# A change to a kernel

A Trainium2 kernel in Tile. Each change is traced through the code before it is run; then its result is given, and at the end why.

## The inputs

From the reference program:

~~~python
D_MODEL = 1024
BATCH = 1
SEQ = 1024
DEPTH = 1
HEAD_DIM = 64
ATTN_HEADS = 8
ATTN_WIDTH = ATTN_HEADS * HEAD_DIM
ROPE_DIM = HEAD_DIM // 4
ROPE_THETA = 500000.0
DILATED_PATTERNS = ((128, 1), (512, 4), (2048, 16))
HG_HEADS = 4
HG_EXPAND = 128
HG_VDIM = 128
HG_KDIM = HG_HEADS * HG_EXPAND
HG_WIDTH = HG_HEADS * HG_VDIM
HG_CHUNK = 64
MIX_WIDTH = ATTN_WIDTH + HG_WIDTH
IN_SIZES = (ATTN_WIDTH, ATTN_WIDTH, ATTN_WIDTH, HG_KDIM, HG_KDIM, HG_WIDTH, HG_WIDTH)
IN_COLS = sum(IN_SIZES)
D_FF = 2816
EPS = 1e-6
NEG_INF = -1e30
kernel_name = 'hymba_longnet_hgrn2_macaron_block'
_drawn_inputs = setup_inputs
def setup_inputs(seed: int = 0) -> dict:
    key = jax.random.key(seed)
    ks = jax.random.split(key, 20)
    f32 = jnp.float32
    def nrm(k, shape, fan_in):
        return jax.random.normal(k, shape, f32) * (fan_in ** -0.5)
    def gain(k, shape):
        return 1.0 + 0.02 * jax.random.normal(k, shape, f32)
    return {
        'x': jax.random.normal(ks[0], (BATCH, SEQ, D_MODEL), f32),
        'ffn1_norm': gain(ks[1], (DEPTH, D_MODEL)),
        'ffn1_w1': nrm(ks[2], (DEPTH, D_MODEL, D_FF), D_MODEL),
        'ffn1_w3': nrm(ks[3], (DEPTH, D_MODEL, D_FF), D_MODEL),
        'ffn1_w2': nrm(ks[4], (DEPTH, D_FF, D_MODEL), D_FF),
        'mix_norm': gain(ks[5], (DEPTH, D_MODEL)),
        'w_in': nrm(ks[6], (DEPTH, D_MODEL, IN_COLS), D_MODEL),
        'q_norm': gain(ks[7], (DEPTH, HEAD_DIM)),
        'k_norm': gain(ks[8], (DEPTH, HEAD_DIM)),
        'hg_lb_logits': 0.1 * jax.random.normal(ks[9], (DEPTH + 1, HG_KDIM), f32),
        'hg_out_norm': gain(ks[10], (DEPTH, HG_VDIM)),
        'w_out': nrm(ks[11], (DEPTH, MIX_WIDTH, D_MODEL), MIX_WIDTH),
        'ffn2_norm': gain(ks[12], (DEPTH, D_MODEL)),
        'ffn2_w1': nrm(ks[13], (DEPTH, D_MODEL, D_FF), D_MODEL),
        'ffn2_w3': nrm(ks[14], (DEPTH, D_MODEL, D_FF), D_MODEL),
        'ffn2_w2': nrm(ks[15], (DEPTH, D_FF, D_MODEL), D_FF),
    }
def setup_inputs(seed=0):
    import zlib
    import numpy as np
    out = dict(_drawn_inputs(seed))
    spreads = {}
    factors = {'ffn1_norm': 5.018,
     'mix_norm': 3.17,
     'q_norm': 8.0,
     'k_norm': 8.0,
     'hg_out_norm': 6.46,
     'ffn2_norm': 7.812}
    for name, (base, spread) in spreads.items():
        noise = np.random.default_rng([zlib.crc32(name.encode()), seed]).standard_normal(out[name].shape)
        drawn = base * np.exp(spread * noise) if base else spread * noise
        out[name] = __import__('jax').numpy.asarray(drawn.astype(out[name].dtype))
    for name, factor in factors.items():
        out[name] = (out[name] * factor).astype(out[name].dtype)
    return out
~~~

## The kernel

This version passes the check below. Parts that the changes do not touch are left out, as marked.

~~~python
from contextlib import ExitStack
import numpy as np
import concourse.bass as bass
import concourse.tile as tile
from concourse import mybir
from concourse.masks import make_identity
from concourse._compat import with_exitstack
F32 = mybir.dt.float32
F32R = mybir.dt.float32r
I32 = mybir.dt.int32
BF16 = mybir.dt.bfloat16
AF = mybir.ActivationFunctionType
ALU = mybir.AluOpType
AX = mybir.AxisListType
PSUM = bass.MemoryType.PSUM
DRAM = bass.MemoryType.DRAM
P = 128
S = 1024
D = 1024
FF = 2816
NT = S // P
KT = D // P
FT = FF // P
HD = 64
NPAIR = 4
HG = 4
SEQ = "aosacaasacabcaca"
# ... lines 28 to 34 stand in the diff
NCH = S // CH
EPS = 1e-6
BIG = 1e30
PATTERNS = ((128, 1), (512, 4), (2048, 16))
@with_exitstack
def hymba_kernel(ctx: ExitStack, tc: tile.TileContext, a, out, stop=None):
    nc = tc.nc
    mm = nc.tensor.matmul
    cst = ctx.enter_context(tc.tile_pool(name="cst", bufs=1))
    ident = cst.tile([P, P], F32, name="ident")
    make_identity(nc, ident)
    nhalf = cst.tile([P, 8], F32, name="nhalf")
    nc.vector.memset(nhalf, -0.5)
    eps_t = cst.tile([P, 1], F32, name="eps_t")
# ... lines 49 to 55 stand in the diff
        nc.scalar.copy(rhi, src)
# ... lines 57 to 72 stand in the diff
        for g in range(2):
            pt = ps.tile([P, 4, P], F32, tag=tag, name=f"pt{t}_{g}", bufs=bufs)
            for k in range(4):
                nc.tensor.transpose(pt[:, k, :], xn[:, (4 * g + k) * P:(4 * g + k + 1) * P], ident)
            res.append(pt)
        return res
    def load_gain(name, wk):
# ... lines 80 to 89 stand in the diff
            return wk.tile([P, 512], F32, tag="tmp", name=f"{n}_{t}", bufs=4)
        p1, p2 = [flat(p) for p in transposed(t, xn, ps, tag, bufs)]
        if t < 4:
            split(unit(0, 0), unit(0, 1), p1)
            split(unit(1, 0), unit(1, 1), p2)
            return
        t1, t2, t3, t4 = (tmp(f"t{i}") for i in range(4))
        nc.vector.tensor_sub(t1, p1, val(0, 0))
        nc.gpsimd.tensor_sub(t1, t1, val(0, 1))
        x12 = t3
        nc.scalar.copy(x12, p1)
        nc.vector.tensor_sub(t3, p2, x12)
        split(unit(2, 0), unit(2, 1), p2)
        nc.vector.tensor_sub(t2, p2, t1)
        split(unit(5, 0), unit(5, 1), t3, nc.gpsimd)
        split(unit(3, 0), unit(3, 1), t1, TEng(nc))
        split(unit(4, 0), unit(4, 1), t2)
        nc.gpsimd.tensor_sub(t4, val(1, 0), t2)
        nc.gpsimd.tensor_add(t4, t4, val(1, 1))
        split(unit(6, 0), unit(6, 1), t4)
    def hidden(i, cb, wa, wb, wc, ps, nraw=4):
        w13 = a[f"ffn{i + 1}_w13"]
        raws, first, gates = {}, {}, {}
        def load(fp, wi, c):
            r = wa.tile([P, KT, P], F32, tag="raw", name=f"raw{fp}_{wi}_{c}", bufs=nraw)
            nc.sync.dma_start(r, w13[2 * fp + c, wi])
            raws[fp, wi, c] = flat(r[:, 0:4, :]), flat(r[:, 4:8, :])
        def parts(src):
            w = wa.tile([P, 2, 512], F32R, tag="w", name="wparts", bufs=4)
            split(w[:, 0, :], w[:, 1, :], src)
            return w
        def product(bank, w, c, start):
# ... lines 122 to 128 stand in the diff
        def out(fp, wi, r, c, ap, res):
            if wi == 0:
                nc.scalar.activation(res, ap, AF.Silu)
                gates[fp, r, c] = res
# ... lines 133 to 139 stand in the diff
            bank = ps.tile([P, 4, P], F32, tag="y", name=f"ba{fp}_{wi}", bufs=6)
            product(bank, parts(a11), 0, True)
            c1 = half(f"c1{fp}_{wi}")
            nc.scalar.copy(c1, flat(bank))
            first[fp, wi] = bank, c1
            return a12, bank
        def early2(fp, wi, a12, bank):
            product(bank, parts(a12), 1, False)
            out(fp, wi, 0, 0, flat(bank), half(f"u{fp}", "u", 2) if wi == 0 else None)
        prepared = {}
        def prepare(fp, wi):
            load(fp, wi, 1)
            (a11, a12), (a21, a22) = raws[fp, wi, 0], raws.pop((fp, wi, 1))
            s1, s2, s3, s4 = (wc.tile([P, 512], F32, tag="s", name=f"s{j}", bufs=4) for j in range(4))
            nc.gpsimd.tensor_add(s1, a21, a22)
            nc.gpsimd.tensor_sub(s2, s1, a11)
            nc.gpsimd.tensor_sub(s3, a11, a21)
            nc.gpsimd.tensor_sub(s4, a12, s2)
            prepared[fp, wi] = a22, s1, s2, s3, s4
        def late(fp, wi, a12=None):
            if (fp, wi) not in prepared:
                prepare(fp, wi)
            bank, c1 = first.pop((fp, wi))
            a22, s1, s2, s3, s4 = prepared.pop((fp, wi))
            bb = ps.tile([P, 4, P], F32, tag="y", name=f"bb{fp}_{wi}", bufs=6)
            bc = ps.tile([P, 4, P], F32, tag="y", name=f"bc{fp}_{wi}", bufs=6)
            u2, u3 = half(f"u2{fp}_{wi}"), half(f"u3{fp}_{wi}")
            product(bb, parts(s2), 4, True)
            nc.vector.tensor_add(u2, flat(bb), c1)
            if a12 is not None:
                early2(fp, wi, *a12)
            product(bb, parts(s3), 5, False)
            nc.vector.tensor_add(u3, flat(bb), c1)
            product(bc, parts(s1), 3, True)
            nc.vector.tensor_add(u3, flat(bc), u3)
            out(fp, wi, 1, 1, u3, u3)
            product(bb, parts(a22), 6, False)
            nc.vector.tensor_add(c1, flat(bb), c1)
            out(fp, wi, 1, 0, c1, c1)
            product(bc, parts(s4), 2, False)
            nc.vector.tensor_add(u2, flat(bc), u2)
            out(fp, wi, 0, 1, u2, u2)
        begun = {}
        def ahead(steps):
            for what, fp, wi in steps:
                if what == 1:
                    begun[fp, wi] = early(fp, wi)
                elif what == 2:
                    early2(fp, wi, *begun[fp, wi])
                else:
                    prepare(fp, wi)
        def rest():
            for fp in range(FT // 2):
                for wi in range(2):
                    if (fp, wi) in begun:
                        late(fp, wi)
# ... lines 196 to 238 stand in the diff
        with tc.manual_schedule(engines=ORDERED1):
            xn = {}
            for t in range(NT + 1):
# ... lines 242 to 281 stand in the diff
    mixA = mp.tile([P, NPAIR, S], F32, name="mixA")
    mc = mx.enter_context(ExitStack())
    mp = mc.enter_context(tc.tile_pool(name="mixc", bufs=1, side="right", reuse_waits="tile"))
    gn = mp.tile([P, 4, HD], F32, name="gn")
    nc.scalar.dma_start(gn[:, 0:2, :], a["q_norm"])
    nc.scalar.dma_start(gn[:, 2:4, :], a["k_norm"])
# ... lines 288 to 301 stand in the diff
    lm = mp.tile([P, HG], F32, name="lm")
    nc.vector.tensor_tensor(lm, lg[:, 0, :], lg[:, 1, :], op=ALU.max)
    for i in range(2):
        nc.vector.tensor_sub(lg[:, i, :], lg[:, i, :], lm)
    nc.scalar.activation(lg, lg, AF.Exp)
    nc.vector.tensor_add(lm, lg[:, 0, :], lg[:, 1, :])
    nc.vector.reciprocal(lm, lm)
    nc.vector.tensor_mul(lb[:, 0, :], lg[:, 0, :], lm)
    nc.vector.tensor_scalar(lb[:, 1, :], lb[:, 0, :], -1.0, 1.0, op0=ALU.mult, op1=ALU.add)
    ww = mc.enter_context(tc.tile_pool(name="ww", bufs=1, side="right", reuse_waits="tile"))
    with ExitStack() as st:
        hp = st.enter_context(tc.tile_pool(name="hg", bufs=2, side="right", reuse_waits="tile"))
        ps = st.enter_context(tc.tile_pool(name="psh", bufs=2, space=PSUM, reuse_waits="tile"))
# ... lines 315 to 317 left out
        fst = hp.tile([P, S], F32, name="fst", bufs=1)
        nc.gpsimd.memset(fst, 0.0)
        zero = hp.tile([P, P], F32, name="zero", bufs=1)
        nc.gpsimd.memset(zero, 0.0)
        def project(j):
            u = [ps.tile([P, 512], F32, tag="pj", name=f"pj{j}_{h}", bufs=3) for h in range(2)]
            w = []
            for c in range(2):
# ... lines 326 to 336 stand in the diff
            return hp.tile([P, S], F32, tag=n, name=n, bufs=bufs)
        nat = 0
        for h in range(HG):
            uf, uq, ui, ug = (slice(0, 0),) * 4
            uf = project(4 * h)
            f = wide("f", 1)
            for c in range(2):
                nc.scalar.activation(f[:, c * 512:c * 512 + 512], uf[c], AF.Sigmoid)
            nc.vector.tensor_scalar(f, f, lb[:, 1, h:h + 1], lb[:, 0, h:h + 1], op0=ALU.mult, op1=ALU.add)
            kd = wide("kd")
            nc.vector.tensor_scalar(kd, f, -1.0, 1.0, op0=ALU.mult, op1=ALU.add)
# ... lines 348 to 351 left out
            nc.vector.tensor_tensor_scan(FP, f, fst, 0.0, op0=ALU.mult, op1=ALU.add)
# ... lines 353 to 358 left out
            nc.vector.tensor_tensor(ke.rearrange("p (n c) -> p n c", c=CH), kd.rearrange("p (n c) -> p n c", c=CH),
                                    fl.unsqueeze(2).broadcast_to([P, NCH, CH]), op=ALU.mult)
            uq = project(4 * h + 1)
            qd = wide("qd")
            for c in range(2):
                cs = slice(c * 512, c * 512 + 512)
                nc.vector.tensor_mul(qd[:, cs], uq[c], FP[:, cs])
            ui = project(4 * h + 2)
            vt = wide("vt", 1)
            for c in range(2):
                nc.scalar.copy(vt[:, c * 512:c * 512 + 512], ui[c])
            v = hp.tile([P, NT, P], F32, tag="v", name=f"v{h}")
            kt = hp.tile([P, NT, P], F32, tag="kt", name=f"kt{h}")
            for src, dst in ((vt, v), (ke, kt)):
                for g in range(2):
                    pt = ps.tile([P, 4, P], F32, tag="m", name=f"hpt{h}_{g}", bufs=3)
                    for k in range(4):
                        c = 4 * g + k
                        nc.tensor.transpose(pt[:, k, :], src[:, c * P:(c + 1) * P], ident)
                    nc.scalar.copy(dst[:, 4 * g:4 * g + 4, :], pt)
            ug = project(4 * h + 3)
            for c in range(2):
                nc.scalar.activation(mixR[:, h, c * 512:c * 512 + 512], ug[c], AF.Silu)
            state = zero
            for half in range(2):
                R = ps.tile([P, 4, P], F32, tag="R", name=f"R{h}_{half}")
                for q in range(4):
                    t = 4 * half + q
                    tsl = slice(t * P, (t + 1) * P)
                    am = attm[nat % 3]
                    nat += 1
                    pa = ps.tile([P, P], F32, tag="m", name=f"pa{h}_{t}", bufs=3)
                    mm(pa, kd[:, tsl], qd[:, tsl], start=True, stop=True)
                    nc.vector.copy_predicated(am, tril, pa)
                    mm(R[:, q, :], v[:, t, :], am, start=True, stop=False, skip_group_check=True)
                    for c in range(2):
                        n = 2 * t + c
                        csl = slice(n * CH, n * CH + CH)
                        rows = slice(c * CH, c * CH + CH)
                        mm(R[:, q, c * CH:c * CH + CH], state, qd[:, csl], start=False, stop=(c == 1),
                           skip_group_check=True)
                        if n < NCH - 1:
                            pu = ps.tile([P, P], F32, tag="m", name=f"pu{h}_{n}", bufs=3)
                            mm(pu, kt[rows, t, :], v[rows, t, :], start=True, stop=True)
                            ns = hp.tile([P, P], F32, tag="st", name=f"st{h}_{n}", bufs=3)
                            nc.vector.scalar_tensor_tensor(ns, state, fl[:, n:n + 1], pu, op0=ALU.mult, op1=ALU.add)
                            state = ns
                sq = hp.tile([P, 512], F32, tag="sq", name=f"sq{h}_{half}", bufs=1)
                nc.scalar.activation(sq, R, AF.Square)
                pss = ps.tile([P, 512], F32, tag="m", name=f"pss{h}_{half}", bufs=3)
                mm(pss, ones, sq, start=True, stop=True)
                rs = hp.tile([P, 512], F32, tag="rs", name=f"rs{h}_{half}", bufs=1)
                nc.scalar.activation(rs, pss, AF.Sqrt, scale=1.0 / P, bias=eps_t)
                nc.vector.reciprocal(rs, rs)
                nc.vector.tensor_mul(rs, R.rearrange("p a b -> p (a b)"), rs)
                m = mixR[:, h, half * 512:half * 512 + 512]
                nc.vector.scalar_tensor_tensor(m, rs, won, m, op0=ALU.mult, op1=ALU.mult)
    with ExitStack() as st:
        ap = st.enter_context(tc.tile_pool(name="at", bufs=2, side="right", reuse_waits="tile"))
        ps = st.enter_context(tc.tile_pool(name="psa", bufs=2, space=PSUM, reuse_waits="tile"))
        wt, kv, qs, prob = {}, {}, {}, {}
        def weights(pr):
            for k in range(0, KT, 2):
                raw = ww.tile([P, 2, 384], F32, tag="raw", name=f"araw{pr}_{k}", bufs=3)
                nc.sync.dma_start(raw, a["w_at"][pr, :, k:k + 2, :])
                w = ww.tile([P, 2, 2, 384], F32R, tag="w", name=f"aw{pr}_{k}", bufs=4)
# ... lines 425 to 437 stand in the diff
            if t % 4 == 0:
                kk = ap.tile([P, 2, 2, 512], F32R, tag="kk", name=f"kk{pr}_{t}", bufs=3)
                V = ap.tile([P, 4, 2, HD + 1], F32, tag="V", name=f"V{pr}_{t}", bufs=3)
                nc.gpsimd.memset(V[:, :, :, HD:HD + 1], 1.0)
                kv[pr, t // 4] = kk, V
            V = kv[pr, t // 4][1]
            sq = ap.tile([P, 256], F32, tag="sq", name=f"asq{pr}_{t}")
            nc.scalar.activation(sq, pj[:, 0:256], AF.Square)
            qk = ap.tile([P, 4, HD], F32, tag="qk", name=f"qk{pr}_{t}")
            nc.vector.tensor_tensor(qk, pj[:, 0:256].rearrange("p (g d) -> p g d", g=4), gn, op=ALU.mult)
            nc.scalar.copy(V[:, t % 4, :, 0:HD], pj[:, 256:384].rearrange("p (h d) -> p h d", h=2))
            ss = ap.tile([P, 4], F32, tag="ss", name=f"ass{pr}_{t}")
            nc.vector.tensor_reduce(out=ss, in_=sq.rearrange("p (g d) -> p g d", g=4), op=ALU.add, axis=AX.X)
            nc.vector.tensor_scalar(ss, ss, 1.0 / HD, EPS, op0=ALU.mult, op1=ALU.add)
# ... lines 452 to 460 left out
            nc.gpsimd.tensor_tensor(out=rst, in0=ss, in1=nhalf[:, 0:4], op=ALU.pow)
            qk2 = ap.tile([P, 4, 2, HD], F32, tag="qk2", name=f"qk2{pr}_{t}")
            nc.vector.tensor_tensor(qk2, qk.unsqueeze(2).broadcast_to([P, 4, 2, HD]),
                                    rst.unsqueeze(2).unsqueeze(3).broadcast_to([P, 4, 2, HD]), op=ALU.mult)
            qs[pr, t] = qk2
        def stage_b(pr, t):
            kk = kv[pr, t // 4][0]
            csl = slice((t % 4) * P, (t % 4 + 1) * P)
            qk2 = qs.pop((pr, t))
            pt = ps.tile([P, 4, P], F32, tag="tr", name=f"apt{pr}_{t}")
            for g in range(4):
                nc.tensor.transpose(pt[:, g, :], qk2[:, g, :, :].rearrange("p a d -> p (a d)"), ident)
            qHL = ap.tile([P, 2, P], F32R, tag="qHL", name=f"qHL{pr}_{t}", bufs=3)
            nc.scalar.copy(qHL, pt[:, 0:2, :])
            nc.vector.tensor_sub(qHL[HD:P], pt[HD:P, 0:2, :], qHL[HD:P].bitcast(F32))
            split(kk[:, 0, :, csl], kk[:, 1, :, csl], pt[:, 2:4, :])
            qs[pr, t] = qHL
            yield
        def stage_s(pr, t):
            qHL = qs.pop((pr, t))
            nk = (t + 1) * P
            for h in range(2):
                pr_ = ap.tile([P, S], F32, tag="p", name=f"p{pr}_{t}_{h}", bufs=4)
# ... lines 484 to 495 left out
                nc.scalar.activation(pr_[:, :nk], pr_[:, :nk], AF.Exp, bias=nm[:, 0:1], scale=-1.0)
                prob[pr, t, h] = pr_
                yield
        def stage_c(pr, t):
            pTs = []
            for h in range(2):
                pr_ = prob.pop((pr, t, h))
                pT = ap.tile([P, NT, P], F32, tag="pT", name=f"pT{pr}_{t}_{h}")
                for j0 in range(0, t + 1, 4):
                    j1 = min(t + 1, j0 + 4)
                    pp = ps.tile([P, 4, P], F32, tag="tr", name=f"pp{pr}_{t}_{h}_{j0}")
# ... lines 507 to 510 left out
                    else:
                        nc.scalar.copy(pT[:, j0:j1, :], pp[:, :j1 - j0, :])
                pTs.append(pT)
                yield
            po = ps.tile([P, 2, HD + 1], F32, tag="o", name=f"po{pr}_{t}", bufs=1)
            for h in range(2):
                for j in range(t + 1):
                    mm(po[:, h, :], pTs[h][:, j, :], kv[pr, j // 4][1][:, j % 4, h, :], start=(j == 0), stop=(j == t))
                if h == 0:
                    yield
# ... lines 521 to 523 left out
            nc.vector.tensor_tensor(ao, po[:, :, 0:HD], rc.unsqueeze(2).broadcast_to([P, 2, HD]), op=ALU.mult)
            yield
            pt = ps.tile([P, 4, P], F32, tag="tr", name=f"aot{pr}_{t}")
            nc.tensor.transpose(pt[:, 0, :], ao.rearrange("p h d -> p (h d)"), ident)
            nc.scalar.copy(mixA[:, pr, t * P:(t + 1) * P], pt[:, 0, :])
        def go(g, n=1):
            for _ in range(n):
                if g is not None:
                    next(g, None)
        steps = [(pr, t) for pr in range(NPAIR) for t in range(NT)]
        weights(0)
        gc = None
        with tc.manual_schedule(engines=ORDERED):
            for i in range(len(steps) + 4):
                old = gc
                ga = stage_a(*steps[i]) if i < len(steps) else None
                gs = stage_s(*steps[i - 2]) if 2 <= i < len(steps) + 2 else None
# ... lines 541 to 567 stand in the diff
        wa = pool("f2a", st=s4, side="right")
        s5 = ctx.enter_context(ExitStack())
        ps = pool("pso", st=s5, space=PSUM)
        ahead, rest = hidden(1, cb, wa, wb, wc, ps)
        wk = pool("n2", st=st, side="right")
        order = [4, 5, 6, 7, 0, 1, 2, 3]
        g3 = load_gain("ffn2_norm", wk)
        for n, g in enumerate(groups):
# ... lines 576 to 582 stand in the diff
                    split(wo[hf][:, 0, :], wo[hf][:, 1, :], raw[:, hf * 512:hf * 512 + 512])
                for t in g:
                    for l, j in ((0, 0), (0, 1), (1, 0)):
                        for hf in range(2):
# ... lines 587 to 618 stand in the diff
        r = [w[0].reshape(KT, P, FT, P).transpose(2, 1, 0, 3) for w in (w1, w3)]
        return c(np.stack(r, axis=1))
    def row(v):
        return c(np.broadcast_to(v.reshape(1, -1), (P, v.size)))
    win = i["w_in"][0].reshape(KT, P, 7, 4, P)
    heads = np.stack([win[:, :, s] for s in (4, 3, 5, 6)], axis=3)
    pairs = np.stack([win[:, :, s] for s in (0, 1, 2)], axis=3)
    d = {
        "x": c(i["x"].reshape(NT, P, D)),
        "ffn1_w13": w13(i["ffn1_w1"], i["ffn1_w3"]),
        "ffn2_w13": w13(i["ffn2_w1"], i["ffn2_w3"]),
        "ffn1_w2": c(i["ffn1_w2"].reshape(FT, P, D)),
        "ffn2_w2": c(i["ffn2_w2"].reshape(FT, P, D)),
        "w_hg": c(heads.transpose(2, 3, 1, 0, 4).reshape(16, P, KT, P)),
        "w_at": c(pairs.transpose(2, 1, 0, 3, 4).reshape(NPAIR, P, KT, 384)),
        "w_out": c(i["w_out"].reshape(KT, P, D)),
        "ffn1_norm": row(i["ffn1_norm"]),
        "mix_norm": row(i["mix_norm"]),
# ... lines 637 to 643 left out
    ang = (np.arange(S, dtype=np.float32)[:, None] * inv[None, :]).astype(np.float64)
    co, si = np.cos(ang), np.sin(ang)
    tab = np.stack([np.concatenate([co, co], 1), np.concatenate([-si, si], 1)], 1).astype(np.float32)
    d["rope"] = c(tab.reshape(NT, P, 2, 16).transpose(1, 0, 2, 3))
    dist = (S - P) + np.arange(P)[:, None] - np.arange(S)[None, :]
    times = sum(((dist >= 0) & (dist <= w) & (dist % dl == 0)).astype(np.int64) for w, dl in PATTERNS)
    d["maskn"] = np.where(times > 0, -np.log(np.maximum(times, 1)), BIG).astype(np.float32)
# ... lines 651 to 653 left out
def kernel(**inputs):
# ... lines 655 to 662 left out
    out = nc.dram_tensor("out_x", (NT, P, D), F32, kind="ExternalOutput").ap()
# ... lines 664 to 667 left out
~~~

## The check

Each version is built for the chip and then run in the instruction-level simulator with its race detector on. The run must end, and the outputs must be finite and agree with the reference within bounds. A version can fail by a data race, a semaphore race, a deadlock, NaN or inf, wrong values, a read of memory that it has not written, or a refusal by the build. The simulator fills memory that was never written with NaN and refuses most reads of bytes that still belong to an earlier tile. Tile gives a tile its slot at its first write; tiles of one tag take their slots in the order in which the code first writes them, while other ready work may be reordered; a deadlock over slots is found when the kernel is built. The race detector takes semaphore waits and drains, with what follows from them, as order. Queue order serves between TensorE's matmuls and transposes, except in the row-tile case below; on another engine it does not order a compute instruction's write after an earlier compute instruction's read, whatever the distance. It also counts as data races, when nothing orders them, two engines on one PSUM bank and 32-partition quadrant, reads included; two matmuls from different row tiles of one tiling mode into one bank and quadrant; and two Pool instructions in which different Q7 cores both read or both write the same 16 partitions, the cores being counted from each operand's start partition. A wait on an engine's compute instruction covers its earlier compute instructions. Most reads of SBUF or PSUM bytes last written under another tensor's name are refused, padding included.

## Change 1, to the kernel above

~~~diff
--- before.py
+++ after.py
@@ -28,7 +28,20 @@
 AHEAD1 = {5: [(1, 0, 0)], 6: [(1, 0, 1), (2, 0, 0)], 7: [(1, 1, 0), (2, 0, 1), (3, 0, 0), (1, 1, 1), (2, 1, 0), (2, 1, 1)]}
 AHEAD2 = {6: [(1, 0, 0)], 7: [(1, 0, 1), (2, 0, 0), (3, 0, 0), (2, 0, 1)]}
 TEng = lambda nc: nc.vector
-XNP = ()
+TAKE = (((0, 1), (1, 1), (2, 1)), ((0, 0), (1, 0), (2, 0), (3, 1)), ((3, 0), (4, 1), (5, 1), (4, 0), (6, 1)),
+        ((7, 1), (5, 0), (6, 0), (7, 0)))
+CHUNKS = (2, 3, 3, 3)
+PLACE = [(c, k) for c, n in enumerate(CHUNKS) for k in range(n)]
+NRAW = (4, 4)
+BPOOL = ()
+WORK = (2, 2, 1)
+EQ = 1
+TLAST = 4
+HPOOL = (0, 1)
+XADD = {(1, 1): 0, (1, 2): 1, (2, 1): 2, (2, 2): 3}
+HOFF = (200,200,200,200,1,1,1,1)
+TRP = (('y', 6),)
+ORDEREDY = {mybir.EngineType.PE, mybir.EngineType.DVE, mybir.EngineType.Activation, mybir.EngineType.Pool}
 ORDERED1 = {mybir.EngineType.PE}
 ORDERED = {mybir.EngineType.PE}
 CH = 64
@@ -49,7 +62,8 @@
     nc.vector.memset(eps_t, EPS)
     dram = ctx.enter_context(tc.tile_pool(name="dram", bufs=1, space=DRAM))
     xs = [[dram.tile([P, D], F32, name=f"xs{i}_{t}") for t in range(NT)] for i in range(2)]
-    gd = [[[dram.tile([P, 512], F32, name=f"gd{i}_{f}_{j}") for j in range(2)] for f in range(FT)] for i in range(2)]
+    gd = [[[dram.tile([P, 2, 2 * n, 256], F32, name=f"gd{i}_{c}_{j}") for j in range(2)] for c, n in enumerate(CHUNKS)]
+          for i in range(2)]
     def pool(name, bufs=1, st=ctx, **kw):
         return st.enter_context(tc.tile_pool(name=name, bufs=bufs, reuse_waits="tile", **kw))
     def split(rhi, rlo, src, eng=None):
@@ -57,16 +71,18 @@
         (eng or nc.vector).tensor_sub(rlo, src, rhi.bitcast(F32))
     def flat(x):
         return x.rearrange("p a b -> p (a b)")
-    def normed(t, x_t, gain_bc, wk, bufs=2, eng=None):
-        junk = wk.tile([P, D], BF16, tag="junk", name=f"junk{t}")
+    def rms(t, x_t, junk, wk, eps=EPS):
         ss = wk.tile([P, 1], F32, tag="ss", name=f"ss{t}", bufs=2)
         nc.scalar.activation(junk, x_t, AF.Square, accum_out=ss)
         ms = wk.tile([P, 1], F32, tag="ms", name=f"ms{t}", bufs=2)
-        nc.vector.tensor_scalar(ms, ss, 1.0 / D, EPS, op0=ALU.mult, op1=ALU.add)
+        nc.vector.tensor_scalar(ms, ss, 1.0 / D, eps, op0=ALU.mult, op1=ALU.add)
         rstd = wk.tile([P, 1], F32, tag="rstd", name=f"rstd{t}", bufs=2)
         nc.gpsimd.tensor_tensor(out=rstd, in0=ms, in1=nhalf[:, 0:1], op=ALU.pow)
+        return rstd
+    def normed(t, x_t, gain_bc, wk, bufs=2, eps=EPS):
+        rstd = rms(t, x_t, wk.tile([P, D], BF16, tag="junk", name=f"junk{t}"), wk, eps)
         xn = wk.tile([P, D], F32, tag="x", name=f"xn{t}", bufs=bufs)
-        (eng or nc.vector).scalar_tensor_tensor(xn, x_t, rstd, gain_bc, op0=ALU.mult, op1=ALU.mult)
+        nc.vector.scalar_tensor_tensor(xn, x_t, rstd, gain_bc, op0=ALU.mult, op1=ALU.mult)
         return xn
     def transposed(t, xn, ps, tag, bufs):
         res = []
@@ -80,10 +96,12 @@
         g = wk.tile([P, D], F32, tag="gain", name=f"gain_{name}")
         nc.scalar.dma_start(g, a[name])
         return g
+    def operands(pl, order):
+        return {c: pl.tile([P, 4, 2, 512], F32R, name=f"cb{c}") for c in order}
     def token_side(t, xn, cb, wk, ps, tag, bufs):
         s = t % 4
         def unit(c, j):
-            return cb[:, s, 2 * c + j, :]
+            return cb[c][:, s, j, :]
         def val(c, j):
             return unit(c, j).bitcast(F32)
         def tmp(n):
@@ -122,7 +140,7 @@
             for k in range(4):
                 ks = slice(k * P, k * P + P)
                 for wj, bj in ((0, 0), (0, 1), (1, 0)):
-                    mm(bank, w[:, wj, ks], cb[:, :, 2 * c + bj, ks], start=(start and k == 0 and (wj, bj) == (0, 0)),
+                    mm(bank, w[:, wj, ks], cb[c][:, :, bj, ks], start=(start and k == 0 and (wj, bj) == (0, 0)),
                        stop=(k == 3 and wj == 1), skip_group_check=True)
         def half(n, tag="c", bufs=8):
             return wb.tile([P, 512], F32, tag=tag, name=n, bufs=bufs)
@@ -133,7 +151,8 @@
                 return
             g = gates.pop((fp, r, c))
             (nc.vector if (r, c) in ((0, 0), (1, 1)) else nc.gpsimd).tensor_mul(g, g, ap)
-            nc.scalar.dma_start(gd[i][2 * fp + r][c], g)
+            ch, k = PLACE[fp]
+            nc.scalar.dma_start(gd[i][ch][c][:, :, 2 * k + r, :], g.rearrange("p (a b) -> p a b", a=2))
         def early(fp, wi):
             load(fp, wi, 0)
             a11, a12 = raws[fp, wi, 0]
@@ -196,43 +215,181 @@
                     else:
                         late(fp, wi, early(fp, wi))
         return ahead, rest
-    def back(i, ya, yb, ps, finish):
-        later = []
-        for hh in range(2):
-            py = [[ps.tile([P, 512], F32, tag="y", name=f"py{hh}_{q}_{hf}", bufs=8) for hf in range(2)] for q in range(4)]
-            for f in range(FT):
-                yp, n = (ya, 1) if (hh, f) == (0, 0) else (yb, 3)
-                raw = yp.tile([P, 512], F32, tag="graw", name=f"graw{f}", bufs=n)
-                nc.sync.dma_start(raw, gd[i][f][hh])
-                raw2 = yp.tile([P, D], F32, tag="raw", name=f"raw2{f}", bufs=n)
-                nc.sync.dma_start(raw2, a[f"ffn{i + 1}_w2"][f])
-                g = yp.tile([P, 2, 512], F32R, tag="g", name=f"g{f}", bufs=n)
-                split(g[:, 0, :], g[:, 1, :], raw)
-                w = yp.tile([P, 2, D], F32R, tag="w2", name=f"w2{f}", bufs=n)
-                split(w[:, 0, :], w[:, 1, :], raw2)
-                for q in range(4):
-                    for n, (gj, wj) in enumerate(((0, 0), (0, 1), (1, 0))):
+    ORDER = (0, 4, 1, 5, 3, 6, 2)
+    def staging(i, sg):
+        def load(ch):
+            n, f0 = CHUNKS[ch], 2 * sum(CHUNKS[:ch])
+            b = {}
+            for d, e in ((0, 0), (1, 0), (1, 1), (0, 1)):
+                b[e, d] = sg.tile([P, 3, 512], F32, tag=f"b{e}{d}", name=f"b{e}{d}_{ch}")[:, 0:n, :]
+                nc.sync.dma_start(b[e, d], a[f"ffn{i + 1}_w2"][f0 + e:f0 + 2 * n:2, :, d * 512:d * 512 + 512]
+                                  .rearrange("k p d -> p k d"))
+            return b
+        return load
+    def back(i, b, load, sg, wa, wb, wc, so, ac, ps, plus, last, finish):
+        acc = {t: ac.tile([P, D], F32, name=f"acc{i}_{t}") for t in reversed(range(NT))}
+        nch = len(CHUNKS)
+        todo, early = [], []
+        def work(n):
+            for _ in range(n):
+                if todo:
+                    todo.pop(0)()
+        def prep(ch, b):
+            n = CHUNKS[ch]
+            (b11, b12), (b21, b22) = (b[0, 0], b[0, 1]), (b[1, 0], b[1, 1])
+            o = {}
+            t2 = sg.tile([P, 3, 512], F32, tag="t2", name=f"t2_{ch}")[:, 0:n, :]
+            def first(k):
+                def go():
+                    nc.gpsimd.tensor_sub(b12[:, k, :], b22[:, k, :], b12[:, k, :])
+                    nc.gpsimd.tensor_add(t2[:, k, :], b12[:, k, :], b11[:, k, :])
+                return go
+            early.extend(first(k) for k in range(n))
+            src = {0: b11, 4: t2, 1: b21, 5: b12, 3: b11, 6: b21, 2: b22}
+            def step(c):
+                o[c] = so.tile([P, 3, 2, 512], F32R, tag=f"o{c}", name=f"o{c}_{ch}")
+                def piece(k):
+                    def go():
+                        split(o[c][:, k, 0, :], o[c][:, k, 1, :], src[c][:, k, :],
+                              nc.gpsimd if (c, k) in BPOOL else None)
+                        if c == 0:
+                            nc.gpsimd.tensor_sub(b11[:, k, :], b22[:, k, :], t2[:, k, :])
+                        elif c == 1:
+                            nc.gpsimd.tensor_sub(b21[:, k, :], b21[:, k, :], t2[:, k, :])
+                    return go
+                todo.extend(piece(k) for k in range(n))
+            return o, step
+        def sums(ch, q):
+            n = CHUNKS[ch]
+            a1, a2 = [], []
+            for e, l in ((0, a1), (1, a2)):
+                r = wa.tile([P, 3, 256], F32, tag="raw", name=f"ar{ch}_{q}_{e}", bufs=NRAW[i])
+                nc.sync.dma_start(r[:, 0:n, :], gd[i][ch][q // 2][:, q % 2, e::2, :])
+                l += [r[:, 0:n, 0:P], r[:, 0:n, P:2 * P]]
+            (a11, a21), (a12, a22) = a1, a2
+            yield
+            s1, s2 = (wc.tile([P, 3, P], F32, tag="s", name=f"ys{j}", bufs=4)[:, 0:n, :] for j in (1, 2))
+            nc.gpsimd.tensor_add(s1, a21, a22)
+            nc.gpsimd.tensor_sub(s2, s1, a11)
+            yield {0: a11, 4: s2, 1: a12}
+            nc.gpsimd.tensor_sub(a21, a11, a21)
+            yield {5: a21, 3: s1, 6: a22}
+            s4 = wc.tile([P, 3, P], F32, tag="s", name="ys4", bufs=4)[:, 0:n, :]
+            nc.gpsimd.tensor_sub(s4, a12, s2)
+            yield {2: s4}
+        seq = [(ch, q) for ch in range(nch) for q in range(4)]
+        gens, srcs, parts, banks, ops, steps = {}, {}, {}, {}, {}, {}
+        def start(p):
+            if p < len(seq):
+                gens[p] = sums(*seq[p])
+                next(gens[p])
+                srcs[p] = {}
+        def more(p):
+            if p < len(seq):
+                srcs[p].update(next(gens[p]))
+        def parted(p, j):
+            if j >= 7:
+                p, j = p + 1, j - 7
+            if p < len(seq):
+                n = CHUNKS[seq[p][0]]
+                w = wa.tile([P, 2, 512], F32R, tag="w", name="wparts", bufs=4)
+                v = [w[:, l, 0:n * P].rearrange("p (k t) -> p k t", k=n) for l in range(2)]
+                split(v[0], v[1], srcs[p][ORDER[j]])
+                parts[p, j] = v
+        def pair(p):
+            ch, q = seq[p]
+            n = CHUNKS[ch]
+            c1 = wb.tile([P, 512], F32, tag="c", name=f"yc{ch}_{q}", bufs=8)
+            y = {(r, d): acc[2 * q + r][:, d * 512:d * 512 + 512] for r in range(2) for d in range(2)}
+            bank = {}
+            def product(j, x, new):
+                if new:
+                    bank[x] = ps.tile([P, 512], F32, tag="y", name=f"y{x}{ch}_{q}", bufs=6)
+                v, c = parts.pop((p, j)), ORDER[j]
+                for k in range(n):
+                    for wj, bj in ((0, 0), (0, 1), (1, 0)):
+                        mm(bank[x], v[wj][:, k, :], ops[ch][c][:, k, bj, :],
+                           start=(new and k == 0 and (wj, bj) == (0, 0)),
+                           stop=(k == n - 1 and wj == 1), skip_group_check=True)
+                if q == 3 and ch + 1 < nch:
+                    steps[ch + 1](c)
+            base = c1 if ch == 0 else None
+            def add(r, d, x, base=None):
+                nc.vector.tensor_add(y[r, d], bank[x], y[r, d] if base is None else base)
+            for j, (x, new) in enumerate((("a", True), ("b", True), ("a", False), ("b", False), ("c", True), ("b", False), ("c", False))):
+                parted(p, j + 2)
+                product(j, x, new)
+                if j == 0:
+                    nc.scalar.copy(c1, bank["a"])
+                    if ch > 0:
+                        for r, d in ((0, 1), (1, 1), (1, 0)):
+                            nc.gpsimd.tensor_add(y[r, d], y[r, d], c1)
+                elif j == 1:
+                    add(0, 1, "b", base)
+                elif j == 2:
+                    if ch == 0:
+                        nc.scalar.copy(y[0, 0], bank["a"])
+                    else:
+                        add(0, 0, "a")
+                elif j == 3:
+                    add(1, 1, "b", base)
+                elif j == 4:
+                    add(1, 1, "c")
+                elif j == 5:
+                    add(1, 0, "b", base)
+                else:
+                    add(0, 1, "c")
+                if j == 0:
+                    start(p + 2)
+                elif j in (3, 4, 5):
+                    more(p + 1)
+                if early and (q > 1 or j % 2):
+                    early.pop(0)()
+                work(WORK[0 if q == 3 else 1 if ch + 1 < nch else 2])
+        with tc.manual_schedule(engines=ORDEREDY):
+            ops[0], steps[0] = prep(0, b)
+            while early:
+                early.pop(0)()
+            start(0)
+            start(1)
+            for c in ORDER[0:3]:
+                steps[0](c)
+            work(1)
+            more(0)
+            parted(0, 0)
+            work(3)
+            more(0)
+            parted(0, 1)
+            more(0)
+            for c in ORDER[3:7]:
+                steps[0](c)
+            for p, (ch, q) in enumerate(seq):
+                if q == 0:
+                    if ch + 1 < nch:
+                        b = load(ch + 1)
+                    else:
+                        last()
+                if q == EQ and ch + 1 < nch:
+                    ops[ch + 1], steps[ch + 1] = prep(ch + 1, b)
+                if (ch, q) in XADD:
+                    for t in (2 * XADD[ch, q], 2 * XADD[ch, q] + 1):
                         for hf in range(2):
-                            mm(py[q][hf], g[:, gj, q * P:q * P + P], w[:, wj, hf * 512:hf * 512 + 512],
-                               start=(f == 0 and n == 0), stop=(f == FT - 1 and n == 2))
-            for r in later:
-                r()
-            for q in range(4):
-                r = finish(4 * hh + q, py[q])
-                if r is not None:
-                    if hh == 0:
-                        later.append(r)
-                    else:
-                        r()
+                            cs = slice(hf * 512, hf * 512 + 512)
+                            todo.append(plus(t, hf, acc[t][:, cs], cs))
+                pair(p)
+                if ch == nch - 1:
+                    two = [finish(t, acc[t]) for t in (2 * q + 1, 2 * q)]
+                    todo.extend(g for gs in zip(*two) for g in gs)
+        return lambda: work(len(todo))
     big = ctx.enter_context(ExitStack())
     st = ctx.enter_context(ExitStack())
     cbp = pool("cb1", st=big)
-    cb = cbp.tile([P, 4, 14, 512], F32R, name="cb1")
-    wa = pool("f1a", st=st)
-    wb = pool("f1b", st=st)
-    wc = pool("f1c", st=st)
+    cb = operands(cbp, ORDER)
+    wa = pool("f1a", st=st, side="right")
+    wc = pool("f1c", st=st, side="right")
+    wb = pool("f1b", st=st, side="right")
     ps = pool("ps1", st=st, space=PSUM)
-    ahead, rest = hidden(0, cb, wa, wb, wc, ps, 5)
+    ahead, rest = hidden(0, cb, wa, wb, wc, ps, NRAW[0])
     with ExitStack() as s2:
         wk = pool("n1", st=s2, side="right")
         g1 = load_gain("ffn1_norm", wk)
@@ -242,40 +399,59 @@
                 if t < NT:
                     x_t = wk.tile([P, D], F32, tag="xi", name=f"x{t}", bufs=2)
                     nc.sync.dma_start(x_t, a["x"][t])
-                    xn[t] = normed(t, x_t, g1, wk, eng=nc.gpsimd if t in XNP else None)
+                    xn[t] = normed(t, x_t, g1, wk)
                 if t == 0:
                     continue
                 t -= 1
                 token_side(t, xn[t], cb, wk, ps, *(("tr", 2), ("y", 6))[t % 2])
                 if t in AHEAD1:
                     ahead(AHEAD1[t])
-    s2 = ctx.enter_context(ExitStack())
-    ya = pool("y1a", st=s2, side="right")
+    sg = pool("y1s", st=st, side="right")
+    load = staging(0, sg)
+    b = load(0)
     rest()
-    st.close()
+    big.close()
+    so = pool("y1o", st=big)
+    for c in ORDER:
+        so.tile([P, 3, 2, 512], F32R, tag=f"o{c}", name=f"o{c}_")
+    ac = pool("y1c", st=st, side="right")
+    wk = pool("n1b", st=st, side="right")
+    g2 = []
+    def gain():
+        for hf in range(2):
+            g2.append(wb.tile([P, 512], F32, tag="u", name=f"g2_{hf}", bufs=2))
+            nc.scalar.dma_start(g2[hf], a["mix_norm"][:, hf * 512:hf * 512 + 512])
+    def plus1(t, hf, acc, cs):
+        x_t = wb.tile([P, 512], F32, tag="c", name=f"xo{t}_{hf}", bufs=8)
+        nc.sync.dma_start(x_t, a["x"][t][:, cs])
+        return lambda: nc.vector.scalar_tensor_tensor(acc, x_t, 2.0, acc, op0=ALU.mult, op1=ALU.add)
+    def done1(t, acc):
+        nc.sync.dma_start(xs[0][t], acc)
+        normal[t] = acc
+        rstd = []
+        def one():
+            rstd.append(rms(t, acc, wb.tile([P, D], BF16, tag="c", name=f"junk{t}", bufs=8), wk, 4 * EPS))
+        def two():
+            for hf in range(2):
+                cs = slice(hf * 512, hf * 512 + 512)
+                nc.vector.scalar_tensor_tensor(acc[:, cs], acc[:, cs], rstd[0], g2[hf], op0=ALU.mult, op1=ALU.mult)
+        return one, two
+    normal = {}
+    rest = back(0, b, load, sg, wa, wb, wc, so, ac, ps, plus1, gain, done1)
     big.close()
     hp_ = pool("hplain", st=big)
-    hH = hp_.tile([P, KT, S], F32R, name="hH")
-    hL = hp_.tile([P, KT, S], F32R, name="hL")
-    with s2:
-        yp = pool("y1", st=s2)
-        wk = pool("n1b", st=s2)
-        ps = pool("ps1b", st=s2, space=PSUM)
-        g2 = load_gain("mix_norm", wk)
-        def done1(t, py):
-            x_t = wk.tile([P, D], F32, tag="xo", name=f"xo{t}", bufs=4)
-            nc.scalar.dma_start(x_t, a["x"][t])
-            for hf in range(2):
-                c = x_t[:, hf * 512:hf * 512 + 512]
-                nc.vector.scalar_tensor_tensor(c, py[hf], 0.5, c, op0=ALU.mult, op1=ALU.add)
-            nc.scalar.dma_start(xs[0][t], x_t)
-            xn = normed(t, x_t, g2, wk, 5)
-            def rest():
-                for g, pt in enumerate(transposed(t, xn, ps, "y", 8)):
-                    ks, tsl = slice(4 * g, 4 * g + 4), slice(t * P, (t + 1) * P)
-                    split(hH[:, ks, tsl], hL[:, ks, tsl], pt)
-            return rest
-        back(0, ya, yp, ps, done1)
+    hH, hL = [], []
+    for hf in range(2):
+        hH.append(hp_.tile([P, KT, 512], F32R, name=f"hH{hf}"))
+        hL.append(hp_.tile([P, KT, 512], F32R, name=f"hL{hf}"))
+    for t in range(NT):
+        if t == TLAST:
+            rest()
+        with tc.high_priority(HOFF[t]):
+            for g, pt in enumerate(transposed(t, normal[t], ps, *TRP[t % len(TRP)])):
+                ks, tsl = slice(4 * g, 4 * g + 4), slice(t % 4 * P, (t % 4 + 1) * P)
+                split(hH[t // 4][:, ks, tsl], hL[t // 4][:, ks, tsl], pt)
+    st.close()
     mx = ctx.enter_context(ExitStack())
     mp = mx.enter_context(tc.tile_pool(name="mix", bufs=1, side="right", reuse_waits="tile"))
     mixR = mp.tile([P, HG, S], F32, name="mixR")
@@ -288,14 +464,14 @@
     nc.vector.tensor_scalar(gn[:, 0:2, :], gn[:, 0:2, :], -(HD ** -0.5), None, op0=ALU.mult)
     rope = mp.tile([P, NT, 2, 16], F32, name="rope")
     nc.scalar.dma_start(rope, a["rope"])
-    maskn = mp.tile([P, S], F32, name="maskn")
-    nc.scalar.dma_start(maskn, a["maskn"])
     tril = mp.tile([P, P], I32, name="tril")
     nc.scalar.dma_start(tril, a["tril"])
     ones = mp.tile([P, P], F32, name="ones")
     nc.vector.memset(ones, 1.0)
     won = mp.tile([P, 1], F32, name="won")
     nc.scalar.dma_start(won, a["hg_out_norm"])
+    maskn = mp.tile([P, S], F32, name="maskn")
+    nc.scalar.dma_start(maskn, a["maskn"])
     lg = mp.tile([P, 2, HG], F32, name="lg")
     nc.scalar.dma_start(lg, a["hg_lb"])
     lb = mp.tile([P, 2, HG], F32, name="lb")
@@ -326,11 +502,11 @@
                 raw = ww.tile([P, 4, P], F32, tag="raw", name=f"hraw{j}_{c}", bufs=3)
                 nc.sync.dma_start(raw, a["w_hg"][j, :, 4 * c:4 * c + 4, :])
                 w.append(ww.tile([P, 2, 4, P], F32R, tag="w", name=f"hw{j}_{c}", bufs=4))
-                split(w[c][:, 0], w[c][:, 1], raw)
+                split(w[c][:, 0], w[c][:, 1], raw, nc.gpsimd if j in HPOOL else None)
             for h in range(2):
                 for k in range(KT):
                     for wj, r in ((0, hH), (0, hL), (1, hH)):
-                        mm(u[h], w[k // 4][:, wj, k % 4, :], r[:, k, h * 512:h * 512 + 512],
+                        mm(u[h], w[k // 4][:, wj, k % 4, :], r[h][:, k, :],
                            start=(k == 0 and (wj, r) == (0, hH)), stop=(k == KT - 1 and wj == 1))
             return u
         def wide(n, bufs=2):
@@ -425,13 +601,13 @@
                 split(w[:, 0], w[:, 1], raw)
                 wt[pr, k], wt[pr, k + 1] = w[:, :, 0, :], w[:, :, 1, :]
         def stage_a(pr, t):
-            tsl = slice(t * P, (t + 1) * P)
+            tsl = slice(t % 4 * P, (t % 4 + 1) * P)
             pj = ps.tile([P, 384], F32, tag="pj", name=f"apj{pr}_{t}", bufs=2)
             n = 0
             for k in range(KT):
                 w = wt[pr, k]
                 for l, j in ((hH, 0), (hH, 1), (hL, 0)):
-                    mm(pj, l[:, k, tsl], w[:, j, :], start=(n == 0), stop=(n == 3 * KT - 1))
+                    mm(pj, l[t // 4][:, k, tsl], w[:, j, :], start=(n == 0), stop=(n == 3 * KT - 1))
                     n += 1
                 if k < KT - 1:
                     yield
@@ -541,27 +717,23 @@
                 gc = stage_c(*steps[i - 3]) if 3 <= i < len(steps) + 3 else None
                 gb = stage_b(*steps[i - 1]) if 1 <= i < len(steps) + 1 else None
                 d = dict(a=ga, o=old, s=gs, c=gc, b=gb)
+                if i == len(steps):
+                    big.close()
+                    cb = operands(pool("cb2", st=big), (2, 3, 4, 5))
                 for g in SEQ:
                     go(d[g])
+                for t, u in TAKE[i - len(steps)] if i >= len(steps) else ():
+                    v = [cb[2 * (1 + t // 4) + u][:, t % 4, j, :].rearrange("p (m c) -> p m c", m=4) for j in range(2)]
+                    split(v[0], v[1], (mixA, mixR)[u][:, :, t * P:(t + 1) * P])
                 if i < len(steps) and steps[i][1] == NT - 1 and steps[i][0] + 1 < NPAIR:
                     weights(steps[i][0] + 1)
     mc.close()
-    big.close()
-    cbp = pool("cb2", st=big)
-    cb = cbp.tile([P, 4, 14, 512], F32R, name="cb2")
+    cb.update(operands(pool("cb2b", st=big), (0, 1, 6)))
     s4 = ctx.enter_context(ExitStack())
     with ExitStack() as st:
         groups = ((0, 1, 2), (3, 4, 5), (6, 7))
         def mixed(t, m, j):
-            return cb[:, t % 4, 4 * (1 + t // 4) + 2 * (m // 4) + j, (m % 4) * P:(m % 4) * P + P]
-        now = tc.cur_priority
-        for n, g in enumerate(groups):
-            tc.cur_priority = now + 400 * n
-            for src, u in ((mixR, 2), (mixA, 0)):
-                for t in g:
-                    v = [cb[:, t % 4, 4 * (1 + t // 4) + u + j, :].rearrange("p (m c) -> p m c", m=4) for j in range(2)]
-                    split(v[0], v[1], src[:, :, t * P:(t + 1) * P])
-        tc.cur_priority = now
+            return cb[2 * (1 + t // 4) + m // 4][:, t % 4, j, (m % 4) * P:(m % 4) * P + P]
         mx.close()
         wb = pool("f2b", st=s4, side="right")
         wc = pool("f2c", st=s4, side="right")
@@ -576,7 +748,7 @@
             py = {(t, hf): ps.tile([P, 512], F32, tag="y", name=f"po{t}_{hf}", bufs=6) for t in g for hf in range(2)}
             for m in order:
                 raw = wa.tile([P, D], F32, tag="raw", name=f"oraw{m}", bufs=4)
-                nc.sync.dma_start(raw, a["w_out"][m])
+                last = nc.sync.dma_start(raw, a["w_out"][m])
                 wo = []
                 for hf in range(2):
                     wo.append(wa.tile([P, 2, 512], F32R, tag="w", name=f"wo{m}_{hf}", bufs=4))
@@ -587,32 +759,42 @@
                             mm(py[t, hf], mixed(t, m, l), wo[hf][:, j, :],
                                start=(m == order[0] and (l, j) == (0, 0)), stop=(m == order[-1] and l == 1))
             xo = {}
-            for t in g:
-                xo[t] = wk.tile([P, D], F32, tag="xo", name=f"xo2{t}", bufs=3)
-                nc.sync.dma_start(xo[t], xs[0][t])
+            with tc.issue_after(last.ins):
+                for t in g:
+                    xo[t] = wk.tile([P, D], F32, tag="xo", name=f"xo2{t}", bufs=3)
+                    nc.sync.dma_start(xo[t], xs[0][t])
             for t in g:
                 for hf in range(2):
                     c = xo[t][:, hf * 512:hf * 512 + 512]
-                    nc.vector.tensor_add(c, py[t, hf], c)
+                    nc.vector.scalar_tensor_tensor(c, py[t, hf], 2.0, c, op0=ALU.mult, op1=ALU.add)
                 nc.scalar.dma_start(xs[1][t], xo[t])
-                token_side(t, normed(t, xo[t], g3, wk), cb, wk, ps, "tr", 2)
+                token_side(t, normed(t, xo[t], g3, wk, eps=4 * EPS), cb, wk, ps, "tr", 2)
                 if t in AHEAD2:
                     ahead(AHEAD2[t])
     with ExitStack() as s2:
-        ya = pool("y2a", st=s2, side="right")
+        sg = pool("y2s", st=s2, side="right")
+        load = staging(1, sg)
+        b = load(0)
         rest()
-        s5.close()
         big.close()
-        yp = pool("y2", st=s2)
-        ps = pool("ps2b", st=s2, space=PSUM)
-        def done2(t, py):
-            x_t = yp.tile([P, D], F32, tag="xo", name=f"xo{t}", bufs=4)
-            nc.scalar.dma_start(x_t, xs[1][t])
-            for hf in range(2):
-                c = x_t[:, hf * 512:hf * 512 + 512]
-                nc.vector.scalar_tensor_tensor(c, py[hf], 0.5, c, op0=ALU.mult, op1=ALU.add)
-                nc.sync.dma_start(out[t, :, hf * 512:hf * 512 + 512], c)
-        back(1, ya, yp, ps, done2)
+        so = pool("y2o", st=s2)
+        for c in ORDER:
+            so.tile([P, 3, 2, 512], F32R, tag=f"o{c}", name=f"o{c}_")
+        ac = pool("y2c", st=s2, side="right")
+        def plus2(t, hf, acc, cs):
+            x_t = wb.tile([P, 512], F32, tag="c", name=f"xo{t}_{hf}", bufs=8)
+            nc.sync.dma_start(x_t, xs[1][t][:, cs])
+            return lambda: nc.vector.tensor_add(acc, acc, x_t)
+        def done2(t, acc):
+            x_t = sg.tile([P, D], F32, tag=("b00", "b01", "b10", "b11")[t % 4], name=f"xo{t}")
+            def half(hf):
+                def go():
+                    cs = slice(hf * 512, hf * 512 + 512)
+                    nc.scalar.activation(x_t[:, cs], acc[:, cs], AF.Copy, scale=0.5)
+                    nc.sync.dma_start(out[t, :, cs], x_t[:, cs])
+                return go
+            return half(1 - t % 2), half(t % 2)
+        back(1, b, load, sg, wa, wb, wc, so, ac, ps, plus2, lambda: None, done2)()
 def _lay_out(i):
     c = np.ascontiguousarray
     def w13(w1, w3):
~~~

### Trace

1. Diff, in order.
 - Constants `TAKE`, `CHUNKS = (2, 3, 3, 3)`, `PLACE`, `NRAW`, `WORK = (2, 2, 1)`, `EQ`, `XADD`, `TRP`, `ORDEREDY`.
 - DRAM `gd` becomes one tile per chunk and column half, [P, 2, 2n, 256].
 - `rms` is split from `normed`, with `eps` as an argument.
 - `cb` becomes a dictionary of seven [P, 4, 2, 512] tiles; `unit` and `product` index it.
 - `out` stores gates by `PLACE`.
 - `back` is rewritten: `staging` (tags b00..b11), `prep` (t2, o0..o6), `sums`, `parted`, `pair`, a `todo` list, PSUM tag "y" with 6 banks, `acc` in SBUF.
 - First-stage callers: `plus1`, `gain`, `done1`, `hH`/`hL` as two halves, `rest()` at t == 4.
 - `maskn` load moves; `project` splits on Pool for j 0 and 1; `stage_a` indexes halves.
 - `TAKE` splits mixA/mixR into cb2 in the attention tail; `mixed` is re-indexed.
 - Residual scaling by 2; `plus2`, `done2`.

2. Scaling. Does the factor 2 cancel? `acc = 2x + y` is twice x + 0.5y. `rms(..., 4 * EPS)` gives half the true rstd, and the product with the doubled acc is the normal form. `c = 2*py + xo` keeps the doubling. `done2` applies `scale=0.5`. The algebra cancels.

3. Gate layout. `sum(CHUNKS)` = 11 = FT/2. fp 0 goes to (0,0), fp 2 to (1,0), fp 10 to (3,2). The write is `gd[i][ch][c][:, :, 2 * k + r, :]`; the read is `gd[i][ch][q // 2][:, q % 2, e::2, :]`, so e selects r and q picks 256 columns. For n = 3, `e::2` over 6 gives 3 rows, matching `r[:, 0:3, :]`. Shapes agree.

4. Space in the first back stage, per partition: o tiles 7 x 12288 = 86016. wa: 4 x 4096 + 4 x 4096 = 32768. wc: 4 x 2048 = 8192. wb: 8 x 2048 + 2 x 2048 = 20480. sg: 5 x 6144 = 30720. acc: 8 x 4096 = 32768. Together 210944. ident, nhalf, eps and six small wk slots add about 768, giving 211712 against about 208 KiB. It fits, with about 1,100 bytes to spare.

5. Token parts. Is each source in `srcs` before `parted` needs it? `parted(p, j + 2)` at j = 5 wants ORDER[0] = 0 of p+1, and the first `more(p + 1)` runs at j = 3. At j = 6 it wants c = 4, in the same dictionary. In the next pair j = 0..3 want 1, 5, 3, 6, all delivered by j = 4 of the previous pair, and j = 4 wants 2, delivered at j = 5. The sources are present.

6. Weight operands of chunk 0. Is each piece split before its product? n = 2. After the first three steps `todo` holds 6 pieces; `work(1)` and `work(3)` leave 2 (c = 1). The last four steps add 8, so 10 remain. Pair 0 has WORK 2 per product: c = 1 is finished after j = 0, 5 after j = 1, 3 after j = 2, 6 after j = 3, 2 after j = 4. Each product finds its tile complete.

7. Chunk 1 from chunk 0. In pair (0,3) each `product` runs `steps[ch + 1](c)`, appending 3 pieces, then `work(WORK[0])` pops 2. After seven products: 21 - 14 = 7 left, in order c3k2, c6k0, c6k1, c6k2, c2k0, c2k1, c2k2. Pair (1,0) pops `WORK[1]` = 2 per product: all 7 are gone after j = 3. Products j = 4 (c = 3), 5 (c = 6) and 6 (c = 2) are covered. Chunk 2 behaves alike.

8. Chunk 3 from chunk 2. Anything in `todo` before (2,3)? XADD (2,2) appends 4, and pair (2,2) pops 14, so it is empty. Pair (2,3) again leaves the same 7. For pair (3,0), `WORK[0 if q == 3 else 1 if ch + 1 < nch else 2]` has q = 0, and ch + 1 = 4 is not below 4, so the index is 2 and the count is 1. The pops come after each product:
 - after j = 0: c3k2
 - after j = 1: c6k0
 - after j = 2: c6k1
 - after j = 3: c6k2
 - after j = 4: c2k0
 - after j = 5: c2k1
 
 Product j = 4 (c = 3) is complete; j = 5 (c = 6) is complete. Product j = 6 (c = 2) loops `for k in range(n)` with n = 3 and reads `ops[ch][c][:, k, bj, :]` at k = 2. c2k2 is still in `todo`; it is popped only by the `work` at the end of j = 6.

9. Does anything else drain the list first? Between pairs (2,3) and (3,0) the loop runs `last()`, which for the first stage allocates and loads g2. EQ's `prep` needs ch + 1 < nch. XADD has no (3, 0). `early` is a separate list and holds no splits. So the three matmuls at k = 2 are written ahead of the split that fills `o2_3[:, 2, :, :]`.

10. What do those bytes hold? `o[c] = so.tile([P, 3, 2, 512], F32R, tag=f"o{c}", ...)` in a pool with bufs 1: `o2_3` takes the slot of `o2_2` at c2k0. Plane k = 2 (bytes 8192 to 12287) was last written as `o2_2`. Tile derives dependencies from accesses in code order, so the matmul gets no wait on the later split; rather the split waits on the matmul as a write after a read. With that edge the matmul cannot move behind the split. There is no cycle, so no deadlock. The read meets bytes that belong to an earlier tile.

11. Remaining places, briefly. The end of `back`: pairs (3,1), (3,2), (3,3) pop 7 each against 4 appended, so t 0..5 are normalised; t 6 and 7 wait for `rest()` at t == 4, before their transposes. The tag "c" mixes c1, xo and junk, all 2048 bytes, with 8 slots and prompt readers. Pool splits in `project` read SBUF only, so no PSUM operand reaches Pool. `TAKE` covers u = 0 and u = 1 for t 0..7, each after `mixA[t]` is written.

12. Weighing. The missing split at (3,0), product j = 6, k = 2 is met on every schedule in the first FFN's back stage, before attention. It repeats in the second. The simulator should refuse the read of bytes still belonging to `o2_2`, before values are compared. The build has no evident reason to stop earlier. The forecast is a read of another tile's data.

Verdict before the run: it reads memory that it has not written, or goes out of bounds (chance of passing: 4 in 100).

### Result

The version read memory that it had not written, or went out of bounds.

~~~text
RuntimeError: Attempt to read data for sbuf tensor o2_3_4934 (id: 680) accessed memory that's potentially conflicting with
  - o2_2_4404 (line 250, id: 608)
~~~

## Trying a fix

Step 8 found this fault, and steps 9 and 10 trace its bytes: `o2_3` is the tile read by pair (3,0) at j = 6, `o2_2` the previous owner of plane k = 2, c2k2 the late piece. The repair must pop seven pieces within six products; the pace index is wrong only at q 0 of the last chunk.

~~~diff
--- before.py
+++ after.py
@@ -346,5 +346,5 @@
                 if early and (q > 1 or j % 2):
                     early.pop(0)()
-                work(WORK[0 if q == 3 else 1 if ch + 1 < nch else 2])
+                work(WORK[0 if q == 3 else 1 if ch + 1 < nch or q == 0 else 2])
         with tc.manual_schedule(engines=ORDEREDY):
             ops[0], steps[0] = prep(0, b)
~~~

Pair (3,0) now pops two pieces per product, so c2k0 and c2k1 go after j = 2 and c2k2 after j = 3, ahead of product j = 6. Both back stages share the line. Pairs (3,1) to (3,3) keep their pace, because q is not 0 there; the `finish` pieces are appended only after (3,0). No tile or byte is added. The remaining risk is a later fault, in attention or the second FFN, that the stopped run never reached. Chance of passing: 86 in 100.

The patched version passed the check.

The run confirms that two pops per product in pair (3,0) bring every queued split ahead of its matmul, in both back stages, since both calls of `back` were run to the end; it was not run on a chip. The patch cures the fault and gives up only the slower pace of that one pair. Safety still rests on counting: nothing in `product` checks that its pieces have been split, so new `CHUNKS` or `WORK` values need a recount.

## Why change 1 failed

The deciding rule is the check's: most reads of bytes that still belong to an earlier tile are refused, and this matmul's is one. Tile takes its dependencies from accesses in code order, so the split must be written before the matmul that reads it. The old `back` had this by construction, with `split(w[:, 0, :], w[:, 1, :], raw2)` directly before the products of the same `f`.

The code settles the chip too: the split is written after the matmul, so TensorE would multiply chunk 2's operand into `y[0, 1]` and give wrong sums (not run).

The trace in hindsight. Step 8 decided it, and steps 9 and 10 closed the escapes. One count in step 11 is false: pair (3,3) has q == 3, so it takes `WORK[0]` = 2 and can pop 14, not 7. The 4 queued entries are emptied either way, so its conclusion about t 0..5 and t 6 and 7 stands. Recounted and holding: 21 − 14 = 7 left over; pair (1,0) has them gone after j = 3; space 210944 + 768 = 211712 bytes of about 208 KiB. The first run already settles that the build finds room and no deadlock. That the fault repeats in the second stage follows from the shared `back`; the failing run stopped before it, and the patched version passed both stages. The pass also bears out the scaling, gate layout and `TAKE` readings of steps 2, 3 and 11. The deciding step rested on no left-out line.

To carry over. When operand preparation is moved into a queue drained at a fixed rate beside its consumers, count appended against popped pieces up to each consumer, above all in the last chunk where the rate changes.
